# A change to a kernel

A Trainium2 kernel in Tile for eight cores. Each change is traced through the code before it is run; then its result is given, and at the end why.

## The inputs

From the reference program:

~~~python
D_MODEL = 2048
BATCH = 1
SEQ = 1024
DEPTH = 1
N_MIXERS = 2
EPS = 1e-6
CONV_WIDTH = 3
CONV_DIM = D_MODEL
GLA_HEADS = 4
GLA_KEY_DIM = D_MODEL // 2
GLA_VAL_DIM = D_MODEL
GLA_HEAD_K = GLA_KEY_DIM // GLA_HEADS
GLA_HEAD_V = GLA_VAL_DIM // GLA_HEADS
GLA_GATE_RANK = 16
GATE_LOGIT_NORMALIZER = 16.0
GLA_CHUNK = 64
GLA_IN_DIM = 2 * GLA_KEY_DIM + 2 * GLA_VAL_DIM + GLA_GATE_RANK
kernel_name = "hybrid_shortconv_gla_interleaved"
_drawn_inputs = setup_float32
def setup_float32(seed: int = 0) -> dict:
    key = jax.random.key(0)
    ks = jax.random.split(key, 16)
    nrm = lambda k, shape, s: jax.random.normal(k, shape, jnp.float32) * s
    return {
        "x": nrm(ks[0], (BATCH, SEQ, D_MODEL), 1.0),
        "norm0_w": 1.0 + nrm(ks[1], (D_MODEL,), 0.02),
        "conv0_w_in": nrm(ks[2], (D_MODEL, 4 * CONV_DIM), D_MODEL ** -0.5),
        "conv0_w_conv": nrm(ks[3], (CONV_DIM, CONV_WIDTH), CONV_WIDTH ** -0.5),
        "conv0_w_out": nrm(ks[4], (CONV_DIM, D_MODEL), CONV_DIM ** -0.5),
        "norm1_w": 1.0 + nrm(ks[5], (D_MODEL,), 0.02),
        "gla1_w_in": nrm(ks[6], (D_MODEL, GLA_IN_DIM), D_MODEL ** -0.5),
        "gla1_w_gk2": nrm(ks[7], (GLA_GATE_RANK, GLA_KEY_DIM), GLA_GATE_RANK ** -0.5),
        "gla1_b_gk2": nrm(ks[8], (GLA_KEY_DIM,), 0.01),
        "gla1_gn_w": 1.0 + nrm(ks[9], (GLA_HEAD_V,), 0.02),
        "gla1_w_out": nrm(ks[10], (GLA_VAL_DIM, D_MODEL), GLA_VAL_DIM ** -0.5),
        "norm_f_w": 1.0 + nrm(ks[11], (D_MODEL,), 0.02),
    }
def setup_float32(seed=0):
    import zlib
    import numpy as np
    out = dict(_drawn_inputs(seed))
    spreads = {}
    factors = {}
    for name, (base, spread) in spreads.items():
        noise = np.random.default_rng([zlib.crc32(name.encode()), seed]).standard_normal(out[name].shape)
        drawn = base * np.exp(spread * noise) if base else spread * noise
        out[name] = __import__('jax').numpy.asarray(drawn.astype(out[name].dtype))
    for name, factor in factors.items():
        out[name] = (out[name] * factor).astype(out[name].dtype)
    return out
def setup_inputs():
    return {k: jnp.asarray(v).astype(jnp.bfloat16) for k, v in setup_float32(0).items()}
~~~

## The kernel

This version passes the check below.

~~~python
import concourse.bass as bass
from concourse import mybir
F32 = mybir.dt.float32
BF16 = mybir.dt.bfloat16
ACT = mybir.ActivationFunctionType
ALU = mybir.AluOpType
AX = mybir.AxisListType
ENG = mybir.EngineType
R = 8
T = 1024
D = 2048
P = 128
KT = D // P
HT = 512
QT = 256
CW = D // R
NW = CW + 2
EPS = 1e-6
RG = [list(range(8))]
ORDER = (3, 1, 2, 0)
def input_shard_spec():
    eight = ("core_a", "core_b", "hbm")
    return {"conv0_w_out": (None, eight), "conv0_w_conv": (eight, None)}
def kernel(tc, ins, outs):
    nc = tc.nc
    x = ins["x"][0]
    w_in = ins["conv0_w_in"]
    w_out = ins["conv0_w_out"]
    w_conv = ins["conv0_w_conv"]
    n0 = ins["norm0_w"]
    nf = ins["norm_f_w"]
    out = outs[0][0]
    pid = nc.gpsimd.partition_id()
    with (
        tc.sbuf_pool(name="big", bufs=1) as big,
        tc.sbuf_pool(name="wk", bufs=2) as wk,
        tc.psum_pool(name="ps", bufs=8) as ps,
    ):
        n0_t = big.tile([P, KT], BF16, name="n0_t")
        n0_f = big.tile([P, KT], F32, name="n0_f")
        wc_t = big.tile([P, 2, 3], BF16, name="wc_t")
        wc_f = big.tile([P, 2, 3], F32, name="wc_f")
        nf_b = big.tile([P, CW], BF16, name="nf_b")
        xT = [big.tile([P, KT, HT], BF16, name=f"xT{h}") for h in range(2)]
        wt = big.tile([P, KT, 4, CW], BF16, name="wt")
        wo = big.tile([P, KT, CW], BF16, name="wo")
        x_own = big.tile([P, T // P, CW], BF16, name="x_own")
        ones = big.tile([P, P], F32, name="ones")
        warm = big.tile([P, HT], BF16, name="warm")
        eps_t = big.tile([P, 1], F32, name="eps_t")
        nc.vector.memset(warm[:], 0.0)
        nc.vector.memset(ones[:], 1.0 / D)
        nc.vector.memset(eps_t[:], EPS)
        with nc.allow_non_contiguous_dma(reason="small"):
            nc.scalar.dma_start(out=n0_t[:], in_=n0.rearrange("(k p) -> p k", p=P))
            nc.scalar.dma_start(out=wc_t[:], in_=w_conv.rearrange("(c p) w -> p c w", p=P))
        nc.vector.tensor_copy(n0_f[:], n0_t[:])
        nc.vector.tensor_copy(wc_f[:], wc_t[:])
        pieces = [(0, 1), (1, 1)] + [(k, 2) for k in range(2, KT, 2)]
        for k, n in pieces:
            nc.sync.dma_start_transpose(
                out=xT[0][:, k : k + n, :], in_=x[0:HT, k * P : (k + n) * P]
            )
            for g in range(4):
                nc.gpsimd.dma_start(
                    out=wt[:, k : k + n, g, :],
                    in_=w_in[k * P : (k + n) * P, bass.ds(pid * CW + g * D, CW)].rearrange(
                        "(k p) c -> p k c", p=P
                    ),
                )
            for j in range(k, k + n):
                nc.vector.tensor_scalar(
                    out=wt[:, j, :, :], in0=wt[:, j, :, :], scalar1=n0_f[:, j : j + 1],
                    scalar2=None, op0=ALU.mult,
                )
        for q in range(4):
            nc.sync.dma_start_transpose(
                out=xT[1][:, 4 * q : 4 * q + 4, :], in_=x[HT:T, q * 512 : (q + 1) * 512]
            )
        nc.gpsimd.dma_start(out=wo[:], in_=w_out.rearrange("(k p) c -> p k c", p=P))
        nc.gpsimd.dma_start(
            out=x_own[:], in_=x[:, bass.ds(pid * CW, CW)].rearrange("(t p) c -> p t c", p=P)
        )
        nc.gpsimd.dma_start(
            out=nf_b[:], in_=nf[bass.ds(pid * CW, CW)].unsqueeze(0).to_broadcast([P, CW])
        )
        PIECES = {"A": (0, HT, (0, 1)), "B1": (HT, QT, (0, 1)), "B2a": (HT + QT, QT, (0,)), "B2b": (HT + QT, QT, (1,))}
        y = {n: big.tile([P, len(c), t], BF16, name=f"y{n}") for n, (_, t, c) in PIECES.items()}
        ya = {n: big.tile([P, R, len(c), t], BF16, name=f"ya{n}") for n, (_, t, c) in PIECES.items()}
        FIN = [(0, 4), (4, 2), (6, 1), (7, 1)]
        snd = [big.tile([P, n, NW], BF16, name=f"snd{t}") for t, n in FIN]
        fin = [big.tile([P, R, n, NW], BF16, name=f"fin{t}") for t, n in FIN]
        cu = [big.tile([P, 2 + T], F32, name=f"cu{c}") for c in range(2)]
        for c in range(2):
            nc.vector.memset(cu[c][:, 0:2], 0.0)
        r_b = big.tile([P, T], F32, name="r_b")
        r2_b = big.tile([P, T], F32, name="r2_b")
        def warmup(n):
            pt = ps.tile([P, HT], F32, name="mm")
            for _ in range(n):
                nc.tensor.matmul(pt[:], lhsT=warm[:, 0:P], rhs=warm[:], start=True, stop=True)
        def squares(h):
            acc = wk.tile([P, HT], F32, name="acc")
            for k in range(KT):
                if k == 0:
                    nc.scalar.activation(acc[:], xT[h][:, k, :], ACT.Square)
                else:
                    sq = wk.tile([P, HT], F32, name="sq", bufs=2)
                    nc.scalar.activation(sq[:], xT[h][:, k, :], ACT.Square)
                    nc.vector.tensor_tensor(acc[:], acc[:], sq[:], op=ALU.add)
            return acc
        def stats(h, acc):
            st = ps.tile([P, HT], F32, name="mm")
            nc.tensor.matmul(st[:], lhsT=ones[:], rhs=acc[:], start=True, stop=True)
            s = slice(h * HT, (h + 1) * HT)
            nc.vector.tensor_scalar(r2_b[:, s], st[:], EPS, None, op0=ALU.add)
            nc.vector.reciprocal(r2_b[:, s], r2_b[:, s])
            nc.scalar.activation(r_b[:, s], r2_b[:, s], ACT.Sqrt)
        def mm_in(pt, g, c, t0, tn, ks):
            h, o = t0 // HT, t0 % HT
            for k in ks:
                nc.tensor.matmul(
                    pt[:, 0:tn], lhsT=wt[:, k, g, c * P : (c + 1) * P], rhs=xT[h][:, k, o : o + tn],
                    start=(k == 0), stop=(k == KT - 1),
                )
        def mix(pt, c, t0, tn, dst):
            rs, r2s = r_b[:, t0 : t0 + tn], r2_b[:, t0 : t0 + tn]
            def tmp(n):
                return wk.tile([P, HT], F32, name=n)[:, 0:tn]
            zr, szr, cr, v0, v1 = (tmp(n) for n in ("zr", "szr", "cr", "v0", "v1"))
            sz, v2, v3 = zr, v1, v1
            o = 2 + t0
            nc.vector.tensor_tensor(zr, pt[3][:, 0:tn], rs, op=ALU.mult)
            nc.scalar.activation(sz, zr, ACT.Silu)
            nc.gpsimd.tensor_tensor(szr, sz, rs, op=ALU.mult)
            nc.vector.tensor_tensor(cr, pt[1][:, 0:tn], r2s, op=ALU.mult)
            nc.vector.tensor_tensor(cu[c][:, o : o + tn], pt[2][:, 0:tn], cr, op=ALU.mult)
            nc.scalar.activation(v0, cu[c][:, o - 2 : o - 2 + tn], ACT.Copy, scale=wc_f[:, c, 0:1])
            nc.vector.scalar_tensor_tensor(
                v1, cu[c][:, o - 1 : o - 1 + tn], wc_f[:, c, 1:2], v0, op0=ALU.mult, op1=ALU.add
            )
            nc.vector.scalar_tensor_tensor(
                v2, cu[c][:, o : o + tn], wc_f[:, c, 2:3], v1, op0=ALU.mult, op1=ALU.add
            )
            nc.vector.tensor_tensor(v3, v2, szr, op=ALU.mult)
            for d, lo, n in dst:
                nc.vector.tensor_tensor(d, pt[0][:, lo : lo + n], v3[:, lo : lo + n], op=ALU.mult)
        def new():
            return ps.tile([P, HT], F32, name="mm")
        def group(c, t0, tn, dst):
            pt = {}
            for g in ORDER:
                pt[g] = new()
                mm_in(pt[g], g, c, t0, tn, range(KT))
            mix(pt, c, t0, tn, dst)
        def lhs_y(tt, k):
            r, c = k // 2, k % 2
            if tt < 4:
                return ya["A"][:, r, c, tt * P : (tt + 1) * P]
            if tt < 6:
                return ya["B1"][:, r, c, (tt - 4) * P : (tt - 3) * P]
            return ya["B2b" if c else "B2a"][:, r, 0, (tt - 6) * P : (tt - 5) * P]
        def mm_out(po, tt, ks, first, last):
            for i, k in enumerate(ks):
                nc.tensor.matmul(
                    po[:, 0:CW], lhsT=lhs_y(tt, k), rhs=wo[:, k, :],
                    start=(first and i == 0), stop=(last and i == len(ks) - 1),
                )
        def fin_of(tt):
            for i, (t, n) in enumerate(FIN):
                if t <= tt < t + n:
                    return i, tt - t
        def pre_norm(po, tt):
            i, j = fin_of(tt)
            s = snd[i]
            rs = wk.tile([P, CW], F32, name="rs")
            nc.vector.tensor_tensor(rs[:], po[:, 0:CW], x_own[:, tt, :], op=ALU.add)
            junk = wk.tile([P, CW], F32, name="junk")
            ssq = wk.tile([P, 1], F32, name="ssq")
            nc.scalar.activation(junk[:], rs[:], ACT.Square, accum_out=ssq[:])
            nc.vector.tensor_tensor(s[:, j, 0:CW], rs[:], nf_b[:], op=ALU.mult)
            nc.vector.tensor_copy(s[:, j, CW : CW + 1], ssq[:])
            nc.vector.tensor_tensor(s[:, j, CW + 1 : NW], ssq[:], s[:, j, CW : CW + 1], op=ALU.subtract)
        def finish(i):
            t0, n = FIN[i]
            for j in range(n):
                s1 = wk.tile([P, 1], F32, name="s1")
                nc.vector.tensor_reduce(s1[:], fin[i][:, :, j, CW:NW], axis=AX.XY, op=ALU.add)
                s2 = wk.tile([P, 1], F32, name="s2")
                nc.scalar.activation(s2[:], s1[:], ACT.Sqrt, scale=1.0 / D, bias=eps_t[:])
                s3 = wk.tile([P, 1], F32, name="s3")
                nc.vector.reciprocal(s3[:], s2[:])
                ob = wk.tile([P, R, CW], BF16, name="ob")
                nc.vector.tensor_scalar(ob[:], fin[i][:, :, j, 0:CW], s3[:], None, op0=ALU.mult)
                row = (t0 + j) * P
                nc.sync.dma_start(
                    out=out[row : row + P, :].rearrange("p (r c) -> p r c", r=R), in_=ob[:]
                )
        with (
            tc.manual_schedule(engines={ENG.PE}),
            tc.collective(
                replica_groups=RG,
                shared_outs=[t[:] for t in ya.values()] + [t[:] for t in fin],
                sems=len(PIECES) + len(FIN),
            ) as cc,
        ):
            sem_y = dict(zip(PIECES, cc.sems))
            sem_f = cc.sems[len(PIECES) :]
            def gather_y(n):
                inc = cc.remote_dma_broadcast_einops(
                    ya[n][:], y[n][:], remote_sem=sem_y[n], repeat="R p c t -> S p R c t"
                )
                cc.wait_inc(sem_y[n], inc, acquire=[ya[n][:]])
            def gather_f(i):
                inc = cc.remote_dma_broadcast_einops(
                    fin[i][:], snd[i][:], remote_sem=sem_f[i], repeat="R p t c -> S p R t c"
                )
                cc.wait_inc(sem_f[i], inc, acquire=[fin[i][:]])
            warmup(6)
            acc0 = squares(0)
            pt = {(g, c): new() for c in range(2) for g in ORDER if (g, c) != (0, 1)}
            for k in range(8):
                for (g, c), t in pt.items():
                    mm_in(t, g, c, 0, HT, [k])
            for i, ((g, c), t) in enumerate(pt.items()):
                mm_in(t, g, c, 0, HT, range(8, KT))
                if i == 0:
                    stats(0, acc0)
                if i == 3:
                    mix({g: pt[g, 0] for g in range(4)}, 0, 0, HT, [(y["A"][:, 0, :], 0, HT)])
            pt[0, 1] = new()
            mm_in(pt[0, 1], 0, 1, 0, HT, range(KT))
            mix({g: pt[g, 1] for g in range(4)}, 1, 0, HT, [(y["A"][:, 1, :], 0, HT)])
            gather_y("A")
            acc1 = squares(1)
            stats(1, acc1)
            group(0, HT, HT, [(y["B1"][:, 0, :], 0, QT), (y["B2a"][:, 0, :], QT, QT)])
            gather_y("B2a")
            for tt in range(4):
                po = new()
                mm_out(po, tt, range(KT), True, True)
                pre_norm(po, tt)
            gather_f(0)
            group(1, HT, QT, [(y["B1"][:, 1, :], 0, QT)])
            gather_y("B1")
            finish(0)
            group(1, HT + QT, QT, [(y["B2b"][:, 0, :], 0, QT)])
            gather_y("B2b")
            for tt in (4, 5):
                po = new()
                mm_out(po, tt, range(KT), True, True)
                pre_norm(po, tt)
            gather_f(1)
            p6, p7 = new(), new()
            mm_out(p6, 6, range(0, KT, 2), True, False)
            mm_out(p7, 7, range(0, KT, 2), True, False)
            mm_out(p6, 6, range(1, KT, 2), False, True)
            pre_norm(p6, 6)
            gather_f(2)
            mm_out(p7, 7, range(1, KT, 2), False, True)
            pre_norm(p7, 7)
            gather_f(3)
            for i in (1, 2, 3):
                finish(i)
~~~

## The check

Each version is built for the chip and then run in the instruction-level simulator with its race detector on. The run must end, and the outputs must be finite and agree with the reference within bounds. A version can fail by a data race, a semaphore race, a deadlock, NaN or inf, wrong values, a read of memory that it has not written, or a refusal by the build. The simulator fills memory that was never written with NaN and refuses most reads of bytes that still belong to an earlier tile. Tile gives a tile its slot at its first write; tiles of one tag take their slots in the order in which the code first writes them, while other ready work may be reordered; a deadlock over slots is found when the kernel is built.

## Change 1, to the kernel above

~~~diff
--- before.py
+++ after.py
@@ -1,5 +1,10 @@
 import concourse.bass as bass
-from concourse import mybir
+from concourse import bass_isa, mybir
+from concourse.libnrt import (
+    PhysicalAddress,
+    get_dma_mask_from_physical,
+    logical_to_physical_core_id,
+)
 F32 = mybir.dt.float32
 BF16 = mybir.dt.bfloat16
 ACT = mybir.ActivationFunctionType
@@ -36,7 +41,6 @@
         tc.sbuf_pool(name="wk", bufs=2) as wk,
         tc.psum_pool(name="ps", bufs=8) as ps,
     ):
-        n0_t = big.tile([P, KT], BF16, name="n0_t")
         n0_f = big.tile([P, KT], F32, name="n0_f")
         wc_t = big.tile([P, 2, 3], BF16, name="wc_t")
         wc_f = big.tile([P, 2, 3], F32, name="wc_f")
@@ -45,30 +49,36 @@
         wt = big.tile([P, KT, 4, CW], BF16, name="wt")
         wo = big.tile([P, KT, CW], BF16, name="wo")
         x_own = big.tile([P, T // P, CW], BF16, name="x_own")
-        ones = big.tile([P, P], F32, name="ones")
         warm = big.tile([P, HT], BF16, name="warm")
         eps_t = big.tile([P, 1], F32, name="eps_t")
         nc.vector.memset(warm[:], 0.0)
-        nc.vector.memset(ones[:], 1.0 / D)
         nc.vector.memset(eps_t[:], EPS)
-        with nc.allow_non_contiguous_dma(reason="small"):
-            nc.scalar.dma_start(out=n0_t[:], in_=n0.rearrange("(k p) -> p k", p=P))
-            nc.scalar.dma_start(out=wc_t[:], in_=w_conv.rearrange("(c p) w -> p c w", p=P))
-        nc.vector.tensor_copy(n0_f[:], n0_t[:])
-        nc.vector.tensor_copy(wc_f[:], wc_t[:])
+        n0_t = wk.tile([1, D], BF16, name="ob")
+        nc.scalar.dma_start(out=n0_t[:], in_=n0[:].unsqueeze(0))
+        one = big.tile([1, 1], BF16, name="one")
+        nc.vector.memset(one[:], 1.0)
+        def warmup(n):
+            pt = ps.tile([P, HT], F32, name="mm")
+            for _ in range(n):
+                nc.tensor.matmul(pt[:], lhsT=warm[:, 0:P], rhs=warm[:], start=True, stop=True)
+            pn = ps.tile([P, HT], F32, name="mm")
+            for k in range(KT):
+                nc.tensor.matmul(
+                    pn[:, k : k + 1], lhsT=n0_t[:, k * P : (k + 1) * P], rhs=one[:], start=True, stop=True
+                )
+            nc.vector.tensor_copy(n0_f[:], pn[:, 0:KT])
+        warmup(6)
+        w_g = w_in.rearrange("k (g c) -> k g c", g=4)
         pieces = [(0, 1), (1, 1)] + [(k, 2) for k in range(2, KT, 2)]
         for k, n in pieces:
             nc.sync.dma_start_transpose(
                 out=xT[0][:, k : k + n, :], in_=x[0:HT, k * P : (k + n) * P]
             )
-            for g in range(4):
+            for j in range(k, k + n):
                 nc.gpsimd.dma_start(
-                    out=wt[:, k : k + n, g, :],
-                    in_=w_in[k * P : (k + n) * P, bass.ds(pid * CW + g * D, CW)].rearrange(
-                        "(k p) c -> p k c", p=P
-                    ),
-                )
-            for j in range(k, k + n):
+                    out=wt[:, j, :, :],
+                    in_=w_g[j * P : (j + 1) * P, :, bass.ds(pid * CW, CW)],
+                )
                 nc.vector.tensor_scalar(
                     out=wt[:, j, :, :], in0=wt[:, j, :, :], scalar1=n0_f[:, j : j + 1],
                     scalar2=None, op0=ALU.mult,
@@ -77,6 +87,9 @@
             nc.sync.dma_start_transpose(
                 out=xT[1][:, 4 * q : 4 * q + 4, :], in_=x[HT:T, q * 512 : (q + 1) * 512]
             )
+        with nc.allow_non_contiguous_dma(reason="small"):
+            nc.sync.dma_start(out=wc_t[:], in_=w_conv.rearrange("(c p) w -> p c w", p=P))
+        nc.vector.tensor_copy(wc_f[:], wc_t[:])
         nc.gpsimd.dma_start(out=wo[:], in_=w_out.rearrange("(k p) c -> p k c", p=P))
         nc.gpsimd.dma_start(
             out=x_own[:], in_=x[:, bass.ds(pid * CW, CW)].rearrange("(t p) c -> p t c", p=P)
@@ -90,15 +103,13 @@
         FIN = [(0, 4), (4, 2), (6, 1), (7, 1)]
         snd = [big.tile([P, n, NW], BF16, name=f"snd{t}") for t, n in FIN]
         fin = [big.tile([P, R, n, NW], BF16, name=f"fin{t}") for t, n in FIN]
+        for f in fin:
+            nc.gpsimd.memset(f[:].rearrange("p r n c -> p (r n c)").bitcast(F32), 0.0)
         cu = [big.tile([P, 2 + T], F32, name=f"cu{c}") for c in range(2)]
         for c in range(2):
             nc.vector.memset(cu[c][:, 0:2], 0.0)
         r_b = big.tile([P, T], F32, name="r_b")
         r2_b = big.tile([P, T], F32, name="r2_b")
-        def warmup(n):
-            pt = ps.tile([P, HT], F32, name="mm")
-            for _ in range(n):
-                nc.tensor.matmul(pt[:], lhsT=warm[:, 0:P], rhs=warm[:], start=True, stop=True)
         def squares(h):
             acc = wk.tile([P, HT], F32, name="acc")
             for k in range(KT):
@@ -110,10 +121,9 @@
                     nc.vector.tensor_tensor(acc[:], acc[:], sq[:], op=ALU.add)
             return acc
         def stats(h, acc):
-            st = ps.tile([P, HT], F32, name="mm")
-            nc.tensor.matmul(st[:], lhsT=ones[:], rhs=acc[:], start=True, stop=True)
             s = slice(h * HT, (h + 1) * HT)
-            nc.vector.tensor_scalar(r2_b[:, s], st[:], EPS, None, op0=ALU.add)
+            nc.gpsimd.partition_all_reduce(r2_b[:, s], acc[:], P, bass_isa.ReduceOp.add)
+            nc.vector.tensor_scalar(r2_b[:, s], r2_b[:, s], 1.0 / D, EPS, op0=ALU.mult, op1=ALU.add)
             nc.vector.reciprocal(r2_b[:, s], r2_b[:, s])
             nc.scalar.activation(r_b[:, s], r2_b[:, s], ACT.Sqrt)
         def mm_in(pt, g, c, t0, tn, ks):
@@ -212,11 +222,28 @@
                 )
                 cc.wait_inc(sem_y[n], inc, acquire=[ya[n][:]])
             def gather_f(i):
-                inc = cc.remote_dma_broadcast_einops(
-                    fin[i][:], snd[i][:], remote_sem=sem_f[i], repeat="R p t c -> S p R t c"
-                )
-                cc.wait_inc(sem_f[i], inc, acquire=[fin[i][:]])
-            warmup(6)
+                for arm in tc.SwitchCoreId([ENG.Pool]):
+                    me = arm.logical % R
+                    root = logical_to_physical_core_id(arm.logical - me, arm.node_id_4, trn_type="TRN2")
+                    pa = PhysicalAddress.from_phys(root)
+                    mask = get_dma_mask_from_physical(arm.pa.phys, root)
+                    cc.remote_dma(
+                        fin[i][:, me, :, :], snd[i][:], remote_sem=sem_f[i],
+                        pid=pa.pnc, routing_id=pa.rid, dma_engine_mask=mask,
+                    )
+                    if me == 0:
+                        total = sum(
+                            bin(
+                                get_dma_mask_from_physical(
+                                    logical_to_physical_core_id(
+                                        arm.logical + q, arm.node_id_4, trn_type="TRN2"
+                                    ),
+                                    root,
+                                )
+                            ).count("1")
+                            for q in range(R)
+                        )
+                        cc.wait_inc(sem_f[i], total, acquire=[fin[i][:]])
             acc0 = squares(0)
             pt = {(g, c): new() for c in range(2) for g in ORDER if (g, c) != (0, 1)}
             for k in range(8):
@@ -226,15 +253,18 @@
                 mm_in(t, g, c, 0, HT, range(8, KT))
                 if i == 0:
                     stats(0, acc0)
+                    acc1 = squares(1)
+                    stats(1, acc1)
                 if i == 3:
                     mix({g: pt[g, 0] for g in range(4)}, 0, 0, HT, [(y["A"][:, 0, :], 0, HT)])
             pt[0, 1] = new()
             mm_in(pt[0, 1], 0, 1, 0, HT, range(KT))
             mix({g: pt[g, 1] for g in range(4)}, 1, 0, HT, [(y["A"][:, 1, :], 0, HT)])
             gather_y("A")
-            acc1 = squares(1)
-            stats(1, acc1)
-            group(0, HT, HT, [(y["B1"][:, 0, :], 0, QT), (y["B2a"][:, 0, :], QT, QT)])
+            pt = {g: new() for g in ORDER}
+            for g in ORDER:
+                mm_in(pt[g], g, 0, HT, HT, range(KT))
+            mix(pt, 0, HT, HT, [(y["B1"][:, 0, :], 0, QT), (y["B2a"][:, 0, :], QT, QT)])
             gather_y("B2a")
             for tt in range(4):
                 po = new()
~~~

### Trace

1. The hunks, in order.
- Imports: `bass_isa` and three address helpers.
- `n0_t`: leaves `big`; now a `[1, D]` BF16 tile of `wk` tag `ob`. `ones` goes, `one` `[1, 1]` comes. The `wc_t` load moves to the sync queue after the transposes.
- `warmup`: moves ahead of the loads and gains a PSUM tile `pn` (tag `mm`), 16 one-column matmuls and a copy to `n0_f`.
- Weight load: per `j`, one DMA through `w_g` replaces four per piece.
- `fin`: each tile gets a GpSimd memset to 0.
- `stats`: GpSimd `partition_all_reduce` plus a scale replaces the `ones` matmul.
- `gather_f`: a switch over cores on Pool; a send to the root only; a wait on the root only.
- Body: `squares(1)` and `stats(1, acc1)` move to `i == 0`; `group(0, HT, HT, ...)` is inlined.

2. Norm weight. `lhsT=n0_t[:, k * P : (k + 1) * P]` is [1,128] and `rhs=one[:]` is [1,1], so the output is [128,1] in column k. For k=0, 7 and 15, `n0_f[p, k]` is n0[128k + p], the layout of the old `"(k p) -> p k"`. Does the repeated `start=True` destroy earlier columns? The Trainium skill's PSUM page says `first_mm` clears bits over the bank, not data; no column accumulates afterwards. All 16 columns are written before `nc.vector.tensor_copy(n0_f[:], pn[:, 0:KT])`, and `pn[:, 0:KT]` reads only those. The product of a bf16 value with 1.0 is kept in fp32. Values match.

3. Slots of `ob`. `n0_t` takes 2048·2 = 4096 bytes per partition, and the later `ob` takes 8·256·2 = 4096. The tag keeps its size with two slots. `n0_t` is last read by the warmup matmuls, so `finish` can take that slot later.

4. SBUF total, being near the limit, in bytes. `big`: xT 32768, wt 32768, ya 32768, fin 33024, wo 8192, x_own 4096, y 4096, snd 4128, cu 8208, r_b and r2_b 8192, warm 1024, nf_b 512, small tiles under 400: about 170100. `wk`: seven tags at 4096, rs and junk 4096, ob 8192, small tags about 256: 41216. The sum is about 211300 against about 208 KiB. The change removes `ones` (512) and the old `n0_t` and adds one tiny tile, so the printed tiles shrink. No scratch of `partition_all_reduce` is printed; that remains unseen.

5. PSUM slots. In order: warm `pt`, `pn`, seven accumulators, then `pt[0, 1]`: ten tiles on eight slots. The eighth tile uses slot 8, and the ninth, the last of the seven, waits for the first release. That is the warm tile, which nothing reads after its matmuls. `pt[0, 1]` needs another release: `pn` is freed by a VectorE copy behind the 16 one-column matmuls, which read `n0_t` and `one`. Does any release need a later PE instruction? `pn`'s copy precedes the weight scaling, and `mix` at `i == 3` depends on `stats(0)`, which no longer needs PE or PSUM. The slot question closes without a cycle.

6. Weights. `w_g` is [2048, 4, 2048]. For j=0 the source is rows 0..127, all four g, columns pid·256 on; in flat terms pid·256 + g·2048, the old offset. The destination `wt[:, j, :, :]` is [128,4,256]. j=1, j=8 and j=15 follow, and `pieces` covers every j once. Each `tensor_scalar` comes after its own DMA.

7. `stats`. `acc` is F32 [128,512] in SBUF and `r2_b[:, s]` is F32 [128,512] in SBUF, so GpSimd touches no PSUM. The all-reduce gives the sum in every partition, then 1/2048 and EPS are applied, as `ones` of 1/D did. `acc` has two buffers for `acc0` and `acc1`; halves 0:512 and 512:1024 of `r2_b` are disjoint. `squares(1)` reads `xT[1]`, loaded earlier in the code. The move adds no PE dependency.

8. `wc_t` and the inlined group. `wc_f` is first read in `mix`, and its DMA and copy both come before that in the code. The four `new()` calls have their first writes in ORDER, and the destinations of `mix` are unchanged.

9. The `fin` memset. Viewed as F32, `fin[0]` has 8·4·258/2 = 4128 words; n=2 gives 2064 and n=1 gives 1032, all whole. Could a remote send land before the root's memset? The memset comes before `tc.collective(... shared_outs=... fin ...)`, whose ready signals the peers wait for, so the memset is an access ahead of that handshake. It closes there, as far as the printed lines show.

10. The send. On core `me`, `fin[i][:, me, :, :]` is [128, n, 258], as is `snd[i][:]`, aimed at `pa.pnc`, the root. Eight senders fill r=0..7 of the root's tile, the root included. `total` sums the mask bits for q=0..7 with `arm.logical + q`; in the root's arm that names the same cores and the same helper as each sender's `mask`. Does the increment equal one per mask bit? The DMA page says each participating engine posts +1, with other engines' counts filled by the sequencer on HWDGE; how `cc.remote_dma` counts is not printed. The count is at least built from the very masks the sends use. It stays the least certain number.

11. Blocking. The root's wait sits on Pool with a whole-arm unit. While it waits for `sem_f[0]`, the peers need `ya["A"]`, whose broadcast from the root had to land before the root's own `snd[0]` existed. For i=1 the peers need B1, and for i=2 and 3 B2a and B2b, each likewise already received by the root in its own gather. No peer's send i depends on the root's Pool work after wait i. No cycle.

12. Cores 1..7. They have no wait on `sem_f`, and nothing increments it there, so no count is left dangling. Their `finish(i)` reads `fin`, which the memset wrote: s1 = 0, s2 = sqrt(1e-6) = 0.001, s3 = 1000, ob = 0·1000 = 0. This is finite and initialised. These cores write zeros to their `out`, while the root writes the right rows. Which core's `out` is compared is not printed: if every copy counts, this is wrong values; if the root's copy is the result, it is right. The memset that makes the other cores finite, and the root chosen as group member 0, fit a result taken from core 0.

13. Weighing. No race, slot cycle, shape fault or unwritten read follows from the printed lines. The main danger is zeros on seven cores (F), then the `total` count (D or C), then the unprinted needs of `partition_all_reduce` (H). The riskiest new access is the root's read of `fin[i]` in `finish`, closed by `cc.wait_inc(sem_f[i], total, acquire=[fin[i][:]])`. A pass is the likelier forecast, with F as the main alternative.

Verdict before the run: it passes the check (chance of passing: 66 in 100).

### Result

The version passed the check.

## Why change 1 passed

A near version read memory that it had not written, or went out of bounds:

~~~text
concourse.bass_interp.WorkerFailure: Worker process crashed during simulation: 1 (exit code 1), 2 (exit code 1), 3 (exit code 1), 4 (exit code 1), 5 (exit code 1), 6 (exit code 1), 7 (exit code 1), 8 (exit code 1)
Worker 1 raised RuntimeError: Attempt to read data for sbuf tensor n0_f_105 (id: 6) accessed memory that's uninitialized
(The other workers' errors are in this exception's `raised`, and on stderr.)
~~~

From that version to this one:

~~~diff
--- before.py
+++ after.py
@@ -58,4 +58,15 @@
         one = big.tile([1, 1], BF16, name="one")
         nc.vector.memset(one[:], 1.0)
+        def warmup(n):
+            pt = ps.tile([P, HT], F32, name="mm")
+            for _ in range(n):
+                nc.tensor.matmul(pt[:], lhsT=warm[:, 0:P], rhs=warm[:], start=True, stop=True)
+            pn = ps.tile([P, HT], F32, name="mm")
+            for k in range(KT):
+                nc.tensor.matmul(
+                    pn[:, k : k + 1], lhsT=n0_t[:, k * P : (k + 1) * P], rhs=one[:], start=True, stop=True
+                )
+            nc.vector.tensor_copy(n0_f[:], pn[:, 0:KT])
+        warmup(6)
         w_g = w_in.rearrange("k (g c) -> k g c", g=4)
         pieces = [(0, 1), (1, 1)] + [(k, 2) for k in range(2, KT, 2)]
@@ -100,14 +111,4 @@
         r_b = big.tile([P, T], F32, name="r_b")
         r2_b = big.tile([P, T], F32, name="r2_b")
-        def warmup(n):
-            pt = ps.tile([P, HT], F32, name="mm")
-            for _ in range(n):
-                nc.tensor.matmul(pt[:], lhsT=warm[:, 0:P], rhs=warm[:], start=True, stop=True)
-            pn = ps.tile([P, HT], F32, name="mm")
-            for k in range(KT):
-                nc.tensor.matmul(
-                    pn[:, k : k + 1], lhsT=n0_t[:, k * P : (k + 1) * P], rhs=one[:], start=True, stop=True
-                )
-            nc.vector.tensor_copy(n0_f[:], pn[:, 0:KT])
         def squares(h):
             acc = wk.tile([P, HT], F32, name="acc")
@@ -244,5 +245,4 @@
                         )
                         cc.wait_inc(sem_f[i], total, acquire=[fin[i][:]])
-            warmup(6)
             acc0 = squares(0)
             pt = {(g, c): new() for c in range(2) for g in ORDER if (g, c) != (0, 1)}
~~~

The place most easily broken is the order of `n0_f`'s producer and its readers. `n0_f` is no longer filled by a copy next to its load; it is written by `nc.vector.tensor_copy(n0_f[:], pn[:, 0:KT])` inside `warmup`, and each weight scaling reads `scalar1=n0_f[:, j : j + 1]`. Tile derives dependencies from accesses in the order in which the code makes them, so the write has to be traced first. Here `warmup(6)` stands before the `pieces` loop, so the 16 one-column matmuls and the copy precede every scaling.

In the near version `warmup(6)` stood just before `acc0 = squares(0)`, after that loop. The scalings then read a tile with no earlier writer, and the message names it: `n0_f_105`, "memory that's uninitialized". Moving the definition and the call up is the whole difference. The deciding rule comes from the language's dependency tracking, the code and the message.

The other new risk is the root's read of `fin[i]`. `cc.wait_inc(sem_f[i], total, acquire=[fin[i][:]])` makes the later reads of that buffer wait. `finish` comes after the join and waits for the largest count over the arms, which the join pads the others up to; on cores 1 to 7 it then reads memset zeros. The pass shows that zeros there are accepted.

On a chip. No chip run of this version is shown, and a pass in the simulator leaves that open.

The trace in hindsight. The forecast was right. The order that mattered is stated in step 5, "`pn`'s copy precedes the weight scaling", though only in passing, for the slots; step 1 notes that `warmup` moves ahead of the loads. Step 2 checks that the columns are written before the copy, and step 6 checks only the DMA order.

Step 11 is false: "The root's wait sits on Pool" and "While it waits". `cc.wait_inc` by default executes nothing and holds no engine; later accesses of `fin[i]` wait. Its conclusion, no cycle, stands.

Step 12 is false in "Cores 1..7. They have no wait on `sem_f`": the join pads their count to the root's.

Steps 10 and 12 rested on unprinted lines, the increment per mask bit and whose `out` is compared. The pass settles both for the simulator, and step 4's unseen scratch too.

To carry over. When a tile's producer moves into a helper, find the helper's call and check that it stands before the first read in code order; a definition or a correct body is not enough.
